# A change to a kernel

A Trainium2 kernel in Tile for eight cores. Each change is traced through the code before it is run; then its result is given, and at the end why.

## The inputs

From the reference program:

~~~python
D_MODEL = 1024
BATCH = 1
SEQ = 1024
DEPTH = 1
GRID_W = 64
CTX_LEN = 256
D_RNN = D_MODEL
LRU_BLOCKS = 8
LRU_BLOCK_W = D_RNN // LRU_BLOCKS
LRU_CONV_W = 4
LRU_CONV_LEFT = 2
LRU_C = 8.0
NA_HEADS = 16
HEAD_DIM = 64
D_ATT = NA_HEADS * HEAD_DIM
NA_ROWS = 8
NA_COLS = 16
ROPE_BASE = 10000.0
D_FF = ((8 * D_MODEL // 3 + 127) // 128) * 128
FFN_CONV_W = 3
FFN_CONV_LEFT = 1
N_MOD = 6
EPS = 1e-6
NEG_INF = -1e30
IN_SPLITS = (D_RNN, D_RNN + D_ATT, D_RNN + 2 * D_ATT, 2 * D_RNN + 2 * D_ATT, 2 * D_RNN + 3 * D_ATT, 2 * D_RNN + 3 * D_ATT + D_MODEL)
IN_COLS = 2 * D_RNN + 3 * D_ATT + 2 * D_MODEL
CTX_KV_COLS = D_RNN + 2 * D_ATT
kernel_name = 'hybrid_rglru_natten_dit_block'
_drawn_inputs = setup_float32
def setup_float32(seed: int = 0) -> dict:
    key = jax.random.key(0)
    ks = jax.random.split(key, 32)
    L = DEPTH
    def nrm(k, shape, scale):
        return jax.random.normal(k, shape, jnp.float32) * scale
    a0 = jax.random.uniform(ks[15], (L, 2, D_RNN), jnp.float32, 0.9, 0.999)
    return {
        'x': nrm(ks[0], (BATCH, SEQ, D_MODEL), 1.0),
        'c': nrm(ks[1], (BATCH, D_MODEL), 1.0),
        'ctx': nrm(ks[2], (BATCH, CTX_LEN, D_MODEL), 1.0),
        'c_ctx': nrm(ks[3], (D_MODEL,), 1.0),
        'w_mod': nrm(ks[4], (L, D_MODEL, N_MOD * D_MODEL), 0.5 * D_MODEL ** -0.5),
        'b_mod': nrm(ks[5], (L, N_MOD * D_MODEL), 0.02),
        'norm_mix_g': 1.0 + nrm(ks[6], (L, D_MODEL), 0.02),
        'norm_ffn_g': 1.0 + nrm(ks[7], (L, D_MODEL), 0.02),
        'w_in': nrm(ks[8], (L, D_MODEL, IN_COLS), D_MODEL ** -0.5),
        'lru_conv_w': nrm(ks[9], (L, LRU_CONV_W, D_RNN), LRU_CONV_W ** -0.5),
        'lru_conv_b': nrm(ks[10], (L, D_RNN), 0.02),
        'lru_wa': nrm(ks[11], (L, 2, LRU_BLOCKS, LRU_BLOCK_W, LRU_BLOCK_W), LRU_BLOCK_W ** -0.5),
        'lru_ba': nrm(ks[12], (L, 2, D_RNN), 0.02),
        'lru_wx': nrm(ks[13], (L, 2, LRU_BLOCKS, LRU_BLOCK_W, LRU_BLOCK_W), LRU_BLOCK_W ** -0.5),
        'lru_bx': nrm(ks[14], (L, 2, D_RNN), 0.02),
        'lru_lambda': jnp.log(a0) - jnp.log1p(-a0),
        'q_norm_g': 1.0 + nrm(ks[16], (L, HEAD_DIM), 0.02),
        'k_norm_g': 1.0 + nrm(ks[17], (L, HEAD_DIM), 0.02),
        'na_rpb': nrm(ks[18], (L, NA_HEADS, 2 * NA_ROWS - 1, 2 * NA_COLS - 1), 0.1),
        'w_rnn_out': nrm(ks[19], (L, D_RNN, D_MODEL), D_RNN ** -0.5),
        'w_na_out': nrm(ks[20], (L, D_ATT, D_MODEL), D_ATT ** -0.5),
        'w_out': nrm(ks[21], (L, D_MODEL, D_MODEL), D_MODEL ** -0.5),
        'w_up': nrm(ks[22], (L, D_MODEL, 2 * D_FF), D_MODEL ** -0.5),
        'ffn_conv_w': nrm(ks[23], (L, FFN_CONV_W, 2 * D_FF), FFN_CONV_W ** -0.5),
        'ffn_conv_b': nrm(ks[24], (L, 2 * D_FF), 0.02),
        'w_down': nrm(ks[25], (L, D_FF, D_MODEL), D_FF ** -0.5),
    }
def setup_float32(seed=0):
    import zlib
    import numpy as np
    out = dict(_drawn_inputs(seed))
    spreads = {}
    factors = {'ctx': 4.167,
     'norm_mix_g': 8.0,
     'norm_ffn_g': 8.0,
     'lru_conv_b': 5.432,
     'lru_ba': 8.0,
     'lru_bx': 8.0,
     'q_norm_g': 8.0,
     'k_norm_g': 8.0,
     'na_rpb': 39.143,
     'ffn_conv_b': 8.0}
    for name, (base, spread) in spreads.items():
        noise = np.random.default_rng([zlib.crc32(name.encode()), seed]).standard_normal(out[name].shape)
        drawn = base * np.exp(spread * noise) if base else spread * noise
        out[name] = __import__('jax').numpy.asarray(drawn.astype(out[name].dtype))
    for name, factor in factors.items():
        out[name] = (out[name] * factor).astype(out[name].dtype)
    return out
def setup_inputs():
    return {k: jnp.asarray(v).astype(jnp.bfloat16) for k, v in setup_float32(0).items()}
~~~

## The kernel

This version passes the check below. Parts that the changes do not touch are left out, as marked.

~~~python
import numpy as np
import ml_dtypes
from concourse import mybir, bass
from concourse.libnrt import get_dma_mask_from_physical, logical_to_physical_core_id, PhysicalAddress
A = mybir.AluOpType
AF = mybir.ActivationFunctionType
AX = mybir.AxisListType
BF = mybir.dt.bfloat16
F32 = mybir.dt.float32
ALL = ("core_a", "core_b", "hbm")
EPS = 1e-6
NWARM = 20
BIG = 1e30
def input_shard_spec():
    return {
        "x": (None, ALL, None),
        "c": (None, ALL),
        "ctx": (None, ALL, None),
        "c_ctx": (ALL,),
        "w_mod": (None, ALL, None),
        "lru_conv_w": (None, None, ALL),
        "lru_conv_b": (None, ALL),
# ... lines 23 to 30 left out
class Mem:
    def __init__(self, pool):
        self.pool = pool
        self.placed = []
        self.plan = {}
    def decl(self, name, shape, dt, t0, t1):
        n = 1
        for s in shape[1:]:
            n *= s
        size = n * (4 if dt == F32 else 2)
        size = (size + 63) // 64 * 64
        self.plan[name] = [shape, dt, size, t0, t1, None]
    def _pack(self, order):
        placed, top = [], 0
        for name in order:
            p = self.plan[name]
            off = 0
            for lo, hi in sorted((o, o + z) for (o, z, u, v) in placed if not (p[4] < u or v < p[3])):
                if off + p[2] <= lo:
                    break
# ... lines 51 to 55 left out
    def solve(self, limit):
# ... lines 57 to 59 left out
        for i in range(400):
            noise = rng.uniform(0.5, 2.0, len(names)) if i else np.ones(len(names))
            dur = 1.0 if i % 2 else 0.0
            key = {n: self.plan[n][2] * z * (1 + dur * (self.plan[n][4] - self.plan[n][3])) for n, z in zip(names, noise)}
# ... lines 64 to 69 left out
    def get(self, name):
        shape, dt, size, t0, t1, off = self.plan[name]
        return self.pool.tile(shape, dt, offset=off, name=name)
def kernel(tc, ins, outs):
    nc = tc.nc
    out = outs[0]
    G = [list(range(8))]
    V, S, P_, T = nc.vector, nc.scalar, nc.gpsimd, nc.tensor
# ... lines 78 to 103 left out
    with tc.sbuf_pool(name="sb", bufs=1) as pool, \
         tc.psum_pool(name="pA", bufs=2) as pA, \
         tc.psum_pool(name="pB", bufs=2) as pB, \
         tc.psum_pool(name="pC", bufs=2) as pC, \
         tc.tile_pool(name="dr", bufs=1, space=bass.MemoryType.DRAM) as dpool:
        M = Mem(pool)
        D = M.decl
        END = 9
# ... lines 112 to 133 left out
        D("xsc", [128, 8, 32], BF, 0, 1)
        D("xla", [128, 8, 4, 128], BF, 0, 1)
        D("xlb", [128, 8, 4, 128], BF, 0, 1)
        D("xlc", [128, 8, 8, 32], BF, 0, 1)
        D("xres", [128, 8, 130], BF, 2.06, 3.3)
        D("mp1", [128, 32], F32, 0, 1)
        D("mg1", [128, 8, 32], F32, 0, 1)
        D("mp2", [128, 48], F32, 2.06, 2.06)
        D("mg2", [128, 8, 48], F32, 2.06, 2.35)
        D("hsel", [128, 2, 8, 8], F32, 2.35, 2.35)
        D("m1", [128, 16, 2], F32, 0, 1)
        D("m2", [128, 32], F32, 1, END)
        D("scx", [128, 8, 2], F32, 0, 1)
        D("scf", [128, 8], F32, 1, END)
        D("mx2h", [128, 8], F32, 1, END)
        D("mx5", [128, 1024], F32, 2.8, END)
        D("diag5", [128, 2, 128], F32, 2.35, 2.8)
        D("onesf", [128, 128], F32, 2.8, 2.8)
        for k in range(8):
            D(f"xm{k}", [128, 1280], BF, 0.6, 2.47)
        for s in range(7):
            D(f"win{s}", [128, 8, 128], BF, 0, 2.47 if s in (3, 5, 6) else 1.5)
        D("xrp", [128, 1286], BF, 0, 1.5)
        D("cdiag", [128, 4, 128], BF, 0.9, 1.5)
        D("xc", [128, 1280], BF, 1, 2.15)
        D("gx", [128, 1024], BF, 2.15, 2.45)
        D("gw", [128, 4, 128], BF, 0, 2.06)
        D("vv", [128, 10, 128], BF, 1, 3)
        D("qp", [128, 1024], BF, 1, 3)
        D("kp", [128, 1280], BF, 1, 3)
        D("qr", [128, 1024], BF, 1, 3)
        D("kr", [128, 1024], BF, 1, 3)
        D("sq", [128, 1280], BF, 1, 1.5)
        D("rs", [128, 1280], F32, 1, 1.5)
        D("uw", [128, 2, 1024], BF, 1, 1.5)
        D("lc", [128, 16], F32, 0.9, 2.7)
        D("mm", [128, 2, 1280], F32, 2.15, 2.45)
        for d in range(2):
            D(f"tr{d}", [128, 1280], F32, 2.0, 2.45)
            D(f"ti{d}", [128, 1280], BF, 2.0, 2.45)
            D(f"a{d}", [128, 1280], F32, 2.15, 2.45)
        D("send1", [128, 8, 3, 130], BF, 0, 3)
        D("recv1", [128, 8, 3, 130], BF, 2.465, 3.5)
# ... lines 177 to 196 left out
        NEARLY = 3
# ... lines 198 to 224 left out
        def g(name):
            if name not in t:
                t[name] = M.get(name)
            return t[name]
        SYNC = mybir.DependencyInfo(mybir.DependencyClass.Sync, mybir.DependencyReason.DATA)
        NOSYNC = mybir.DependencyInfo(mybir.DependencyClass.NoSync, mybir.DependencyReason.DATA)
        def after(inst, *others, sync=True):
            for o in others:
                if o is not None:
                    tc.add_manual_dep(inst.ins, o.ins.name, SYNC if sync else NOSYNC, reason="order")
            return inst
        def ld(out_ap, in_ap, *deps, eng=None):
            return after((eng or nc.sync).dma_start(out=out_ap, in_=in_ap), *deps)
        nc.scalar.preload_act_table_set("natural_log_exp_and_others")
        xt, ct, c2, wm1 = g("xt"), g("ct"), g("c2"), g("wm1")
# ... lines 240 to 244 left out
        ld(wm1[:], ins["w_mod"][0][:, 0:2048])
        pid = nc.sync.partition_id()
        hb = pid & 1
        wv = ins["w_in"][0].rearrange("(k p) (s b c) -> p k s b c", p=128, s=7, b=8)
        def ldwin(s, *deps):
            return ld(g(f"win{s}")[:], wv[:, :, s, bass.ds(pid, 1), :].rearrange("p k b c -> p k (b c)"), *deps)
        ldwin(0)
        ld(ct[:], ins["ctx"][0])
        ident, rotm, blkm, onesm = (consts[:, i] for i in range(4))
        pr0, pr1 = g("pr0"), g("pr1")
        def prow(dst, rows, eng=None):
            r = 0
            for name, n in rows:
                if n:
                    src = ins[name][0]
                    src = src.rearrange("(r c) -> r c", c=128) if len(src.shape) == 1 else src
                    ld(dst[r:r + n, :], src, eng=eng)
                    r += n
                else:
                    src = ins[name][:]
                    ld(dst[r:r + 1, :].rearrange("o (a c) -> o a c", a=2), bass.AP(tensor=src.tensor, offset=src.offset, ap=[[64, 1], [0, 2], [1, 64]]), eng=eng)
                    r += 1
        scr = dpool.tile([1, 1088], BF, name="scr")
# ... lines 268 to 302 left out
        pm = pB.tile([128, 512], F32, name="pb")
        gates = []
        for half in range(2):
            pt1 = pC.tile([128, 512], BF, name="pc")
# ... lines 307 to 321 left out
        pt2 = pC.tile([128, 512], BF, name="pc")
# ... lines 323 to 326 left out
        pc0 = pC.tile([128, 512], BF, name="pc")
# ... lines 328 to 339 left out
        pw = pB.tile([128, 512], F32, name="pb")
        for _ in range(NWARM):
# ... lines 342 to 354 left out
        gw = g("gw")
# ... lines 356 to 375 left out
        V.tensor_tensor(m1[:], m1[:], bmod[:, 0:16].unsqueeze(2).broadcast_to([128, 16, 2]), A.add)
        V.scalar_tensor_tensor(scx[:], m1[:, 8:16], 1.0, gmix.unsqueeze(2).broadcast_to([128, 8, 2]), A.add, A.mult)
        xm = [g(f"xm{k}") for k in range(8)]
        for k in range(8):
            src = xld[k // 4][:, :, k % 4, :]
            dst = xm[k][:, 256:1280].rearrange("p (r c) -> p r c", r=8)
            if k % 4 == 3:
                S.activation(dst, src, AF.Identity, scale=scx[:, k, 0:1], bias=m1[:, k, 0:1])
            else:
                lastxm = V.tensor_scalar(dst, src, scx[:, k, 0:1], m1[:, k, 0:1], A.mult, A.add)
        for k in range(8):
            lastxm = V.tensor_scalar(xm[k][:, 0:256].rearrange("p (r c) -> p r c", r=8), xld[2][:, :, k, :], scx[:, k, 1:2], m1[:, k, 1:2], A.mult, A.add)
        lc = g("lc")
        P_.tensor_scalar(lc[:, 8:9], qg, -0.125, None, A.mult)
        lastpe = [None]
        def proj(s):
            ps = pA.tile([128, 1024], F32, name="pa")
            w = g(f"win{s}")
            for k in range(8):
                for h in range(2):
                    lastpe[0] = T.matmul(ps[:, h * 512:(h + 1) * 512], w[:, k], xm[k][:, 256 + h * 512:256 + (h + 1) * 512], start=k == 0, stop=k == 7)
            return ps
        def projc(s):
            ps = pB.tile([128, 512], F32, name="pb")
            w = g(f"win{s}")
            for k in range(8):
                T.matmul(ps[:, 0:256], w[:, k], xm[k][:, 0:256], start=k == 0, stop=k == 7)
            return ps
        xc = g("xc")
        qp, kp, qr, kr = g("qp"), g("kp"), g("qr"), g("kr")
        last_norm = [None]
        def headnorm(ps, psc, dst, gain):
            sq, rs = g("sq"), g("rs")
            chunks = [(256, 512), (768, 512)] + ([(0, 256)] if psc is not None else [])
            def src(o, n):
                return ps[:, o - 256:o - 256 + n] if o else psc[:, 0:256]
            for o, n in chunks:
                S.activation(sq[:, o:o + n], src(o, n), AF.Square)
            for o, n in chunks:
                pq = pC.tile([128, 512], F32, name="pc")
                T.matmul(pq[:, 0:n], blkm, sq[:, o:o + n], start=True, stop=True)
                S.activation(rs[:, o:o + n], pq[:, 0:n], AF.Ln, bias=eps[:, 0:1])
                last_norm[0] = S.activation(rs[:, o:o + n], rs[:, o:o + n], AF.Exp, scale=-0.5)
            for o, n in chunks:
                od = o if psc is not None else o - 256
                V.scalar_tensor_tensor(dst[:, od:od + n], src(o, n), gain, rs[:, o:o + n], A.mult, A.mult)
                if o:
                    rope(dst[:, od:od + n], kr if psc is not None else qr, o - 256)
        def rope(src, dst, o):
            uw = g("uw")
            sl = slice(o, o + 512)
            V.tensor_tensor(uw[:, 1, sl], src, cs[:, 1, sl], A.mult)
            V.tensor_tensor(uw[:, 0, sl], src, cs[:, 0, sl], A.mult)
            pq = pC.tile([128, 512], F32, name="pc")
            T.matmul(pq[:], rotm, uw[:, 1, sl], start=True, stop=True)
            V.tensor_tensor(dst[:, sl], pq[:], uw[:, 0, sl], A.add)
        ps = proj(0)
        pc1 = pC.tile([128, 512], BF, name="pc")
        after(T.transpose(pc1[:, 0:19], pr1[:], ident[0:19, 0:19]), lastpe[0], sync=False)
        after(V.tensor_copy(par[:, 58:77], pc1[:, 0:19]), lastxm, sync=False)
        z = lc[:, 10:12]
        z2 = lc[:, 12:14]
        V.tensor_scalar(z, lam, -1.0, None, A.mult)
        V.tensor_scalar(z2, lam, -1.0, 0.0, A.mult, A.max)
        V.tensor_tensor(z, z, lam, A.max)
        S.activation(z, z, AF.Exp, scale=-1.0)
        S.activation(z, z, AF.Ln, bias=eps[:, 1:2])
        P_.tensor_tensor(z, z, z2, A.add)
        P_.tensor_scalar(lc[:, 0:2], z, -4.0, None, A.mult)
        P_.tensor_scalar(lc[:, 14:16], z, -8.0, None, A.mult)
        P_.tensor_scalar(lc[:, 4:6], ba, 0.5, None, A.mult)
        P_.tensor_scalar(lc[:, 6:8], bx, 0.5, None, A.mult)
        cdiag = g("cdiag")
        for j in range(4):
            lastcd = P_.tensor_scalar(cdiag[:, j], ident, cw[:, j:j + 1], None, A.mult)
        S.activation(xrp[:, 261:1285], ps[:], AF.Identity)
        ps = projc(0)
        S.activation(xrp[:, 2:258], ps[:, 0:256], AF.Identity)
        psk = proj(1)
        pskc = projc(1)
        headnorm(psk, pskc, kp, kg)
        psq = proj(4)
        headnorm(psq, None, qp, lc[:, 8:9])
        def conv(o, n, base):
            pq = pB.tile([128, 512], F32, name="pb")
            for j in range(4):
                T.matmul(pq[:, 0:n], cdiag[:, j], xrp[:, base + j:base + j + n], start=j == 0, stop=j == 3)
            S.activation(xc[:, o:o + n], pq[:, 0:n], AF.Identity, bias=cb)
        for o, n, base in ((0, 256, 0), (256, 512, 259), (768, 512, 771)):
            conv(o, n, base)
        for h in range(2):
            for a in range(2):
                sl = slice(a * 64, a * 64 + 64)
                sel = P_.affine_select(out=braw[sl, h, :, 16:64], in_=braw[sl, h, :, 16:64], pattern=[[0, 14], [-1, 48]],
                                 compare_op=A.is_ge, fill=BIG, base=55, channel_multiplier=-1)
                after(sel, lastcd, sync=False)
                P_.affine_select(out=braw[sl, h, :, 0:48], in_=braw[sl, h, :, 0:48], pattern=[[0, 14], [1, 48]],
                                 compare_op=A.is_ge, fill=BIG, base=-56, channel_multiplier=1)
        tabs = {}
        for r0, j in ((0, 7), (2, 5), (4, 3), (12, 3), (14, 1)):
            for h in range(2):
                if r0 == 4:
                    tI = g(f"tI{h}")
                    P_.tensor_copy(tI[:, 0:576].rearrange("p (a b) -> p a b", b=64), braw[:, h, 2:11, ::-1])
                    P_.memset(tI[64:128, 0:64], BIG)
                    P_.memset(tI[0:64, 512:576], BIG)
                    P_.memset(tI[:, 576:832], 0.0)
                    for r in (4, 6, 8, 10):
                        tabs[r, h] = tI
                else:
                    tb = g(f"tb{r0}_{h}")
                    P_.tensor_copy(tb[:, 0:512].rearrange("p (a b) -> p a b", b=64), braw[:, h, j - 1:j + 7, ::-1])
                    P_.memset(tb[:, 512:768], 0.0)
                    tabs[r0, h] = tb
        vv = g("vv")
        wv2 = g("win2")
        for tiles in ((0, 1, 2, 3), (8, 9), (4, 5, 6, 7)):
            ps = pB.tile([128, 512], F32, name="pb")
            for i, tt in enumerate(tiles):
                o = 256 + tt * 128 if tt < 8 else (tt - 8) * 128
                for k in range(8):
                    T.matmul(ps[:, i * 128:(i + 1) * 128], xm[k][:, o:o + 128], wv2[:, k], start=k == 0, stop=k == 7)
            S.activation(vv[:, tiles[0]:tiles[0] + len(tiles)], ps[:, 0:128 * len(tiles)].rearrange("p (a b) -> p a b", b=128), AF.Identity)
        chain = [gates[2], gates[2]]
        def paced(out_ap, in_ap):
            i_ = ld(out_ap, in_ap, chain[0])
            chain[0] = chain[1]
            chain[1] = i_
            return i_
        wsq = {}
        for nm, key in (("wr", "w_rnn_out"), ("wn", "w_na_out"), ("wo", "w_out")):
            v_ = ins[key][0].rearrange("(k p) n -> p k n", p=128)
            for i in range(4):
                paced(g(f"{nm}{i}")[:], v_[:, 2 * i:2 * i + 2])
                wsq[nm, 2 * i] = (f"{nm}{i}", 0)
                wsq[nm, 2 * i + 1] = (f"{nm}{i}", 1)
        def wmat(nm, k):
            a, b = wsq[nm, k]
            return g(a)[:, b]
        wuv = ins["w_up"][0].rearrange("(k p) (a h f c) -> p k h a (f c)", p=128, a=2, h=2, f=11)
        def load_wu(j):
            n = 2 if j < 5 else 1
            for a in range(2):
                paced(g(f"wu{j}")[:, :, a, 0:128 * n], wuv[:, :, bass.ds(hb, 1), a, 256 * j:256 * j + 128 * n].rearrange("p k h c -> p k (h c)"))
        gx = g("gx")
        mmt = g("mm")
        keep = {}
        CH = ((0, 256), (256, 512), (768, 512))
        gps = {}
        def gate_pe(d, c):
            o, n = CH[c]
            for wi, which, pp, nm in ((d, 0, pC, "pc"), (2 + d, 1, pB, "pb")):
                pq = pp.tile([128, 512], F32, name=nm)
                T.matmul(pq[:, 0:n], gw[:, wi], xc[:, o:o + n], start=True, stop=True)
                gps[d, c, which] = pq
        def gate_act(d, c):
            o, n = CH[c]
            for which, dst, b in ((0, g(f"tr{d}"), 4 + d), (1, g(f"ti{d}"), 6 + d)):
                i_ = S.activation(dst[:, o:o + n], gps[d, c, which][:, 0:n], AF.Tanh, scale=0.5, bias=lc[:, b:b + 1])
                if d == 0 and c == 0:
                    after(i_, last_norm[0], sync=False)
        def a_act(d):
            S.activation(g(f"a{d}")[:], g(f"tr{d}")[:], AF.Exp, scale=lc[:, d:d + 1], bias=lc[:, d:d + 1])
        def a2_act(d):
            S.activation(mmt[:, d], g(f"tr{d}")[:], AF.Exp, scale=lc[:, 14 + d:15 + d], bias=lc[:, 14 + d:15 + d])
        def clamp(d):
            V.tensor_scalar(mmt[:, d], mmt[:, d], 1.0, None, A.min)
        def tix(d):
            ti = g(f"ti{d}")
            V.scalar_tensor_tensor(ti[:], ti[:], 1.0, xc[:], A.add, A.mult)
        def root(d):
            S.activation(mmt[:, d], mmt[:, d], AF.Sqrt, bias=eps[:, 2:3], scale=-0.25)
            P_.tensor_tensor(mmt[:, d], mmt[:, d], g(f"ti{d}")[:], A.mult)
        def scan(d):
            tr, ti, a_ = g(f"tr{d}"), g(f"ti{d}"), g(f"a{d}")
            b_ = mmt[:, d]
            if d == 0:
                V.tensor_tensor_scan(tr[:], a_[:], b_, 0.0, A.mult, A.add)
            else:
                V.tensor_tensor_scan(tr[:, 0:256][:, ::-1], a_[:, 0:256][:, ::-1], b_[:, 0:256][:, ::-1], 0.0, A.mult, A.add)
                V.tensor_tensor_scan(tr[:, 256:1280][:, ::-1], a_[:, 256:1280][:, ::-1], b_[:, 256:1280][:, ::-1], tr[:, 0:1], A.mult, A.add)
        def yrnn():
            h0, h1 = g("tr0"), g("tr1")
            P_.tensor_tensor(h0[:, 256:1280], h0[:, 256:1280], h1[:, 256:1280], A.add)
            P_.tensor_tensor(send1[:, :, 0, 1:129], h0[:, 256:1280].rearrange("p (a b) -> p a b", a=8), gx[:].rearrange("p (a b) -> p a b", a=8), A.mult)
            P_.tensor_copy(send1[:, 1:8, 0:1, 0:1], send1[:, 0:7, 0:1, 128:129])
            P_.tensor_copy(send1[:, 0:7, 0:1, 129:130], send1[:, 1:8, 0:1, 1:2])
        fps = {}
        def fill_pe(s, h):
            w = g(f"win{s}")
            ps = pC.tile([128, 512], F32, name="pc")
            for k in range(8):
                T.matmul(ps[:], w[:, k], xm[k][:, 256 + h * 512:256 + (h + 1) * 512], start=k == 0, stop=k == 7)
            fps[s, h] = ps
        def fill_out(s, h):
            ps = fps[s, h]
            if s == 3:
                V.tensor_copy(gx[:, h * 512:(h + 1) * 512], ps[:])
            else:
                i = 1 if s == 5 else 2
                S.activation(send1[:, 4 * h:4 * h + 4, i, 1:129], ps[:].rearrange("p (a b) -> p a b", a=4), AF.Tanh, scale=0.5)
        def gelu():
            S.activation(gx[:], gx[:], AF.Gelu_apprx_tanh)
        def gatehalo():
            P_.tensor_copy(send1[:, 1:8, 1:3, 0:1], send1[:, 0:7, 1:3, 128:129])
            P_.tensor_copy(send1[:, 0:7, 1:3, 129:130], send1[:, 1:8, 1:3, 1:2])
        xres, m2 = g("xres"), g("m2")
        def mod2a():
            pm = pC.tile([128, 512], F32, name="pc")
            for b in range(32):
                T.matmul(pm[:, b:b + 1], wm2[:, b * 128:(b + 1) * 128], sc[:, 0:1], start=True, stop=True)
            mp2 = g("mp2")
            V.tensor_copy(mp2[:, 0:32], pm[:, 0:32])
            ptr = pB.tile([128, 1024], BF, name="pb")
            for k in range(8):
# ... lines 591 to 595 left out
            with tc.collective(replica_groups=G, shared_outs=[mg2[:]], sems=1) as cc:
                (r,) = cc.sems
                inc = cc.remote_dma_broadcast_einops(mg2[:], mp2[:], remote_sem=r, repeat="R p f -> S p R f")
                cc.wait_inc(r, inc, acquire=[mg2[:]])
        def mod2b():
            mg2, hsel = g("mg2"), g("hsel")
            V.tensor_reduce(m2[:], mg2[:, :, 0:32].rearrange("p r f -> p f r"), AX.X, A.add)
            V.tensor_tensor(m2[:], m2[:], bmod[:, 16:48], A.add)
            V.tensor_scalar(g("mx2h")[:], m2[:, 0:8], 0.5, None, A.mult)
            V.scalar_tensor_tensor(g("scf")[:], m2[:, 16:24], 1.0, gffn, A.add, A.mult)
            V.tensor_tensor(hsel[:, 0], mg2[:, :, 40:48], hmask[:, 2:10].unsqueeze(2).broadcast_to([128, 8, 8]), A.mult)
            V.tensor_tensor(hsel[:, 1], mg2[:, :, 32:40], hmask[:, 10:18].unsqueeze(2).broadcast_to([128, 8, 8]), A.mult)
            hv = g("diag5")
            for e in range(2):
                V.tensor_reduce(hv[:, 0, e * 8:e * 8 + 8], hsel[:, e].rearrange("p r k -> p k r"), AX.X, A.add)
            P_.tensor_copy(xres[:, :, 0], hv[:, 0, 0:8])
            P_.tensor_copy(xres[:, :, 129], hv[:, 0, 8:16])
        def mod2c():
            onesf, diag5, mx5 = g("onesf"), g("diag5"), g("mx5")
            P_.memset(onesf[:], 1.0)
            for hh in range(2):
                pq = pC.tile([128, 512], F32, name="pc")
                for k in range(4):
                    kk = hh * 4 + k
                    V.tensor_scalar(diag5[:, kk % 2], ident, m2[:, 24 + kk:25 + kk], None, A.mult)
                    T.matmul(pq[:, k * 128:(k + 1) * 128], onesf[:], diag5[:, kk % 2], start=True, stop=True)
                V.tensor_copy(mx5[:, hh * 512:(hh + 1) * 512], pq[:])
            fpar = g("fpar")
            pf = pC.tile([128, 512], BF, name="pc")
# ... lines 625 to 629 left out
        def geo(n):
            i = n // 2
            r0 = 2 * i
            start = min(max(r0 - 4, 0), 8)
            nl = 576 if 4 <= r0 <= 10 else 512
            return i, n % 2, r0, start, nl, nl + 256
        def Sx(n):
            i, h, r0, start, nl, tot = geo(n)
            ps = pA.tile([128, 1024], F32, name="pa")
            hs = slice(64 * h, 64 * h + 64)
            T.matmul(ps[:, 0:512], qr[hs, i * 128:(i + 1) * 128], kr[hs, start * 64:start * 64 + 512], start=True, stop=True)
            if nl > 512:
                T.matmul(ps[:, 512:576], qr[hs, i * 128:(i + 1) * 128], kr[hs, start * 64 + 512:start * 64 + 576], start=True, stop=True)
            T.matmul(ps[:, nl:tot], qp[hs, i * 128:(i + 1) * 128], kp[hs, 0:256], start=True, stop=True)
            st_[n, "s"] = ps
        def TTR(n):
            i, h, r0, start, nl, tot = geo(n)
            V.tensor_tensor_reduce(g(f"sS{n % 3}")[:, 0:tot], st_[n, "s"][:, 0:tot], tabs[r0, h][:, 0:tot], 1.0, BIG, A.add, A.min, ast[:, i, h:h + 1])
        def EXP(n):
            i, h, r0, start, nl, tot = geo(n)
            S.activation(g(f"pP{n % 3}")[:, 0:tot], g(f"sS{n % 3}")[:, 0:tot], AF.Exp, scale=-1.0, bias=ast[:, i, h:h + 1], accum_out=ast[:, i, 2 + h:3 + h])
        def TR(n):
            i, h, r0, start, nl, tot = geo(n)
            pP = g(f"pP{n % 3}")
            ptp = pB.tile([128, 1024], BF, name="pb")
            srcs = [c * 128 for c in range(4)] + [nl, nl + 128]
            for c in range(6):
                T.transpose(ptp[:, c * 128:(c + 1) * 128], pP[:, srcs[c]:srcs[c] + 128], ident)
            if nl > 512:
                T.transpose(ptp[0:64, 768:896], pP[:, 512:576], ident)
            st_[n, "t"] = ptp
        def CP(n):
            i, h, r0, start, nl, tot = geo(n)
            pT, ptp = g(f"pT{n % 3}"), st_[n, "t"]
            if n % 2 and n >= 11:
                S.activation(pT[:, 0:6], ptp[:, 0:768].rearrange("p (a b) -> p a b", b=128), AF.Identity)
            else:
                V.tensor_copy(pT[:, 0:6], ptp[:, 0:768].rearrange("p (a b) -> p a b", b=128))
            if nl > 512:
                V.tensor_copy(pT[0:64, 6], ptp[0:64, 768:896])
        def PV(n):
            i, h, r0, start, nl, tot = geo(n)
            pT = g(f"pT{n % 3}")
            if h == 0:
                st_[i, "o"] = pC.tile([128, 512], F32, name="pc")
            po = st_[i, "o"]
            for _ in range(2):
                T.matmul(po[:, 192:512], ident, consts[:].rearrange("p a b -> p (a b)")[:, 0:320], start=True, stop=True)
            oh = po[:, h * 64:(h + 1) * 64]
            vs = [start // 2 + c for c in range(4)] + [8, 9]
            for c in range(6):
                T.matmul(oh, pT[:, c], vv[:, vs[c], h * 64:(h + 1) * 64], start=c == 0, stop=(c == 5 and nl == 512))
            if nl > 512:
                T.matmul(oh, pT[0:64, 6], vv[0:64, start // 2 + 4, h * 64:(h + 1) * 64], start=False, stop=True)
        def FINa(i):
            po, col = st_[i, "o"], ast[:, i]
            V.reciprocal(col[:, 4:6], col[:, 2:4])
            V.tensor_tensor(oN[:, i % 2].rearrange("p (h d) -> p h d", h=2), po[:, 0:128].rearrange("p (h d) -> p h d", h=2),
                            col[:, 4:6].unsqueeze(2).broadcast_to([128, 2, 64]), A.mult)
        def FINb(i):
            pot = st_[i, "o"][:, 128:192].bitcast(BF)
            T.transpose(pot, oN[:, i % 2], ident)
            V.tensor_copy(send2[:, i, 1:129], pot)
            if i > 0:
                P_.tensor_copy(send2[:, i, 0:1], send2[:, i - 1, 128:129])
                P_.tensor_copy(send2[:, i - 1, 129:130], send2[:, i, 1:2])
        def a2a1():
            recv1 = g("recv1")
            with tc.collective(replica_groups=G, shared_outs=[recv1[:]], sems=1) as cc:
                (r,) = cc.sems
                inc = cc.remote_dma_broadcast_einops(recv1[:].rearrange("p r a c -> p r (a c)"), send1[:].rearrange("p r a c -> p r (a c)"),
                                                     remote_sem=r, rearrange="R p S f -> S p R f")
                cc.wait_inc(r, inc, acquire=[recv1[:]])
            for j in range(3):
                load_wu(j)
        pe_fill = {-1: [(gate_pe, 0, 0)], 0: [(mod2a,), (gate_pe, 0, 1)], 1: [(gate_pe, 0, 2)], 2: [(gate_pe, 1, 0)], 3: [(gate_pe, 1, 1)],
                   4: [(gate_pe, 1, 2)], 5: [(fill_pe, 3, 0)], 6: [(fill_pe, 3, 1)], 8: [(fill_pe, 5, 0)], 9: [(fill_pe, 5, 1)],
                   10: [(fill_pe, 6, 0)], 11: [(fill_pe, 6, 1)]}
        act_fill = {0: [(gate_act, 0, 0)], 1: [(gate_act, 0, 1)], 2: [(gate_act, 0, 2)], 3: [(gate_act, 1, 0)], 4: [(gate_act, 1, 1)],
                    5: [(gate_act, 1, 2), (a2_act, 0)], 6: [(a2_act, 1), (a_act, 0)], 9: [(fill_out, 5, 0)], 10: [(fill_out, 5, 1)],
                    11: [(fill_out, 6, 0)], 12: [(fill_out, 6, 1), (gatehalo,), (a2a1,)]}
        act_late = {7: [(root, 0), (root, 1), (gelu,), (a_act, 1)]}
        dve_early = {6: [(fill_out, 3, 0)], 7: [(clamp, 1), (fill_out, 3, 1)]}
        dve_fill = {3: [(tix, 0)], 5: [(clamp, 0)], 6: [(tix, 1)], 7: [(mod2b,)], 8: [(scan, 0)], 9: [(scan, 1), (yrnn,)]}
        def run(tab, n):
            for f, *args in tab.get(n, ()):
                f(*args)
        with tc.manual_schedule(engines={mybir.EngineType.PE, mybir.EngineType.Activation, mybir.EngineType.DVE}):
            Sx(0)
            Sx(1)
            TTR(0)
            EXP(0)
            run(pe_fill, -1)
            for n in range(17):
                run(act_fill, n)
                run(dve_early, n)
                if n + 1 < 16:
                    TTR(n + 1)
                    EXP(n + 1)
                run(act_late, n)
                if n < 16:
                    TR(n)
                if n >= 3 and n % 2 == 1:
                    FINb((n - 3) // 2)
                if n + 2 < 16:
                    Sx(n + 2)
                if n < 16:
                    CP(n)
                if n >= 1:
                    PV(n - 1)
                if n >= 2 and n % 2 == 0:
                    FINa(n // 2 - 1)
                run(pe_fill, n)
                run(dve_fill, n)
            FINb(7)
        recv1 = g("recv1")
        for j in range(3, 6):
            load_wu(j)
        og = [g("og0"), g("og1")]
        t1 = g("t1")
        for mm in range(4):
            pr = pB.tile([128, 512], F32, name="pb")
            for q in range(2):
                m = 2 * mm + q
                for k in range(8):
                    T.matmul(pr[:, q * 130:(q + 1) * 130], wmat("wr", k)[:, m * 128:(m + 1) * 128], recv1[:, k, 0], start=k == 0, stop=k == 7)
            V.scalar_tensor_tensor(t1[:, 2 * mm:2 * mm + 2], recv1[:, 2 * mm:2 * mm + 2, 1], 1.0, pr[:, 0:260].rearrange("p (a b) -> p a b", a=2), A.add, A.mult)
        mod2c()
        recv2 = g("recv2")
# ... lines 759 to 769 left out
        for mm in range(4):
            pn = pC.tile([128, 512], F32, name="pc")
            for q in range(2):
                m = 2 * mm + q
                for k in range(8):
                    T.matmul(pn[:, q * 130:(q + 1) * 130], wmat("wn", k)[:, m * 128:(m + 1) * 128], recv2[:, k], start=k == 0, stop=k == 7)
            V.scalar_tensor_tensor(t2[:], recv1[:, 2 * mm:2 * mm + 2, 2], 1.0, pn[:, 0:260].rearrange("p (a b) -> p a b", a=2), A.add, A.mult)
            V.tensor_tensor(mgd[:, 2 * mm:2 * mm + 2], t1[:, 2 * mm:2 * mm + 2], t2[:], A.add)
        x1r = g("x1r")
        sq2, rs2, xnc = g("sq2"), g("rs2"), g("xnc")
        xn2, xnp = xnc[:, 0], xnc[:, 1]
        mx2h, scf, fpar = g("mx2h"), g("scf"), g("fpar")
        for m in range(8):
            pr = pB.tile([128, 512], F32, name="pb")
            for k in range(8):
                T.matmul(pr[:, 0:130], wmat("wo", k)[:, m * 128:(m + 1) * 128], mgd[:, k], start=k == 0, stop=k == 7)
            V.scalar_tensor_tensor(x1[:, m], pr[:, 0:130], mx2h[:, m:m + 1], xres[:, m], A.mult, A.add)
            lsq = S.activation(sq2[:, m], x1[:, m], AF.Square)
        pq = pC.tile([128, 512], F32, name="pc")
        for m in range(8):
            T.matmul(pq[:, 0:130], onesm, sq2[:, m], start=m == 0, stop=m == 7)
        after(nc.scalar.preload_act_table_set("natural_log_exp_and_others"), lsq, sync=False)
        S.activation(rs2[:], pq[:, 0:130], AF.Ln, bias=eps[:, 0:1])
        S.activation(rs2[:], rs2[:], AF.Exp, scale=-0.5)
        for m in range(8):
            V.scalar_tensor_tensor(x1r[:, m], x1[:, m], scf[:, m:m + 1], rs2[:], A.mult, A.mult)
            if m % 2:
                V.tensor_scalar(xn2[:, m], x1r[:, m], m2[:, 8 + m:9 + m], None, A.add)
            else:
                S.activation(xn2[:, m], x1r[:, m], AF.Identity, bias=m2[:, 8 + m:9 + m])
            for e in range(2):
                P_.tensor_scalar(xn2[:, m, 129 * e:129 * e + 1], xn2[:, m, 129 * e:129 * e + 1], hmask[:, e:e + 1], None, A.mult)
        x1b, x1t = g("x1b"), g("x1t")
        S.activation(x1b[:], x1[:, :, 1:129], AF.Identity)
        ptx = pB.tile([128, 1024], BF, name="pb")
        for k in range(8):
            T.transpose(ptx[:, k * 128:(k + 1) * 128], x1b[:, k], ident)
        S.activation(x1t[:], ptx[:], AF.Identity)
        prcv, part = g("prcv"), g("part")
        hT = g("hT")
        oo, ofp, x1t, mx5 = g("oo"), g("ofp"), g("x1t"), g("mx5")
        ph_ = logical_to_physical_core_id
        with tc.collective(replica_groups=G, shared_outs=[xnp, prcv[:], og[0][:], og[1][:]], sems=4) as cc:
            def to_partner(dst, src, sem):
                for arm in tc.SwitchCoreId([mybir.EngineType.Pool], n=128):
                    me = arm.logical % 8
                    p1 = PhysicalAddress.from_phys(ph_(arm.logical - me + (me ^ 1)))
                    mk = get_dma_mask_from_physical(arm.pa.phys, p1.phys)
                    n = cc.remote_dma(dst, src, remote_sem=sem, pid=p1.pnc, routing_id=p1.rid, dma_engine_mask=mk)
                    cc.wait_inc(sem, bin(mk).count("1"), acquire=[dst])
            to_partner(xnp, xn2, cc.sems[0])
            NF = 5
            jobs = [(f, 0, 1) for f in range(NF)] + [(f, 1, 1) for f in range(NF)] + [(f, 0, 2) for f in range(NF, 11)]
            for ji, (f, s0, ns) in enumerate(jobs):
# ... lines 824 to 826 left out
                for a in range(2):
                    ph = (pB if a == 0 else pC).tile([128, 512], F32, name="pb" if a == 0 else "pc")
# ... lines 829 to 833 left out
                    fi = f + 11 * a
                    S.activation(cvv, pv[:, :, 0:128], AF.Identity, scale=fpar[:, 0, fi:fi + 1], bias=fpar[:, 3, fi:fi + 1])
                    V.scalar_tensor_tensor(cvv, pv[:, :, 1:129], fpar[:, 1, fi:fi + 1], cvv, A.mult, A.add)
                    V.scalar_tensor_tensor(cvv, pv[:, :, 2:130], fpar[:, 2, fi:fi + 1], cvv, A.mult, A.add)
                    halves.append(cvv)
                sl = g(f"sl{ji % 4}")
                S.activation(sl[:, 0:ns], halves[0], AF.Silu)
                P_.tensor_tensor(hT[:, f, s0:s0 + ns], sl[:, 0:ns], halves[1], A.mult)
            def down(slot, pd, nh, last):
                for f in range(11):
                    T.matmul(pd[:, nh * 512:nh * 512 + 512], hT[:, f, slot], g(f"wd{f // 2}")[:, f % 2, nh * 512:nh * 512 + 512],
                             start=f == 0, stop=last and f == 10)
            pd = pA.tile([128, 1024], F32, name="pa")
            down(1, pd, 0, True)
# ... lines 848 to 852 left out
            pd = pA.tile([128, 1024], F32, name="pa")
# ... lines 854 to 876 left out
~~~

## The check

Each version is built for the chip and then run in the instruction-level simulator with its race detector on. The run must end, and the outputs must be finite and agree with the reference within bounds. A version can fail by a data race, a semaphore race, a deadlock, NaN or inf, wrong values, a read of memory that it has not written, or a refusal by the build. The simulator fills memory that was never written with NaN and refuses most reads of bytes that still belong to an earlier tile. Tile gives a tile its slot at its first write; tiles of one tag take their slots in the order in which the code first writes them, while other ready work may be reordered; a deadlock over slots is found when the kernel is built. The race detector takes semaphore waits and drains, with what follows from them, as order. Queue order serves between TensorE's matmuls and transposes, except in the row-tile case below; on another engine it does not order a compute instruction's write after an earlier compute instruction's read, whatever the distance. It also counts as data races, when nothing orders them, two engines on one PSUM bank and 32-partition quadrant, reads included; two matmuls from different row tiles of one tiling mode into one bank and quadrant; and two Pool instructions in which different Q7 cores both read or both write the same 16 partitions, the cores being counted from each operand's start partition. A wait on an engine's compute instruction covers its earlier compute instructions. Most reads of SBUF or PSUM bytes last written under another tensor's name are refused, padding included.

## Change 1, to the kernel above

~~~diff
--- before.py
+++ after.py
@@ -152,7 +152,7 @@
         for k in range(8):
             D(f"xm{k}", [128, 1280], BF, 0.6, 2.47)
         for s in range(7):
-            D(f"win{s}", [128, 8, 128], BF, 0, 2.47 if s in (3, 5, 6) else 1.5)
+            D(f"win{s}", [128, 8, 128], BF, 0, 2.47 if s in (3, 5, 6) else 2.12 if s == 2 else 1.5)
         D("xrp", [128, 1286], BF, 0, 1.5)
         D("cdiag", [128, 4, 128], BF, 0.9, 1.5)
         D("xc", [128, 1280], BF, 1, 2.15)
@@ -487,15 +487,19 @@
                     P_.tensor_copy(tb[:, 0:512].rearrange("p (a b) -> p a b", b=64), braw[:, h, j - 1:j + 7, ::-1])
                     P_.memset(tb[:, 512:768], 0.0)
                     tabs[r0, h] = tb
+        fps = {}
         vv = g("vv")
         wv2 = g("win2")
-        for tiles in ((0, 1, 2, 3), (8, 9), (4, 5, 6, 7)):
+        def vproj(*tiles):
             ps = pB.tile([128, 512], F32, name="pb")
             for i, tt in enumerate(tiles):
                 o = 256 + tt * 128 if tt < 8 else (tt - 8) * 128
                 for k in range(8):
                     T.matmul(ps[:, i * 128:(i + 1) * 128], xm[k][:, o:o + 128], wv2[:, k], start=k == 0, stop=k == 7)
-            S.activation(vv[:, tiles[0]:tiles[0] + len(tiles)], ps[:, 0:128 * len(tiles)].rearrange("p (a b) -> p a b", b=128), AF.Identity)
+            fps["v", tiles[0]] = ps, len(tiles)
+        def vout(t0):
+            ps, nt = fps["v", t0]
+            V.tensor_copy(vv[:, t0:t0 + nt], ps[:, 0:128 * nt].rearrange("p (a b) -> p a b", b=128))
         chain = [gates[2], gates[2]]
         def paced(out_ap, in_ap):
             i_ = ld(out_ap, in_ap, chain[0])
@@ -522,18 +526,17 @@
         keep = {}
         CH = ((0, 256), (256, 512), (768, 512))
         gps = {}
-        def gate_pe(d, c):
+        def gate_pe(d, c, which):
             o, n = CH[c]
-            for wi, which, pp, nm in ((d, 0, pC, "pc"), (2 + d, 1, pB, "pb")):
-                pq = pp.tile([128, 512], F32, name=nm)
-                T.matmul(pq[:, 0:n], gw[:, wi], xc[:, o:o + n], start=True, stop=True)
-                gps[d, c, which] = pq
-        def gate_act(d, c):
+            pq = pB.tile([128, 512], F32, name="pb")
+            T.matmul(pq[:, 0:n], gw[:, d + 2 * which], xc[:, o:o + n], start=True, stop=True)
+            gps[d, c, which] = pq
+        def gate_act(d, c, which):
             o, n = CH[c]
-            for which, dst, b in ((0, g(f"tr{d}"), 4 + d), (1, g(f"ti{d}"), 6 + d)):
-                i_ = S.activation(dst[:, o:o + n], gps[d, c, which][:, 0:n], AF.Tanh, scale=0.5, bias=lc[:, b:b + 1])
-                if d == 0 and c == 0:
-                    after(i_, last_norm[0], sync=False)
+            dst, b = (g(f"ti{d}"), 6 + d) if which else (g(f"tr{d}"), 4 + d)
+            i_ = S.activation(dst[:, o:o + n], gps[d, c, which][:, 0:n], AF.Tanh, scale=0.5, bias=lc[:, b:b + 1])
+            if d == 0 and c == 0 and not which:
+                after(i_, last_norm[0], sync=False)
         def a_act(d):
             S.activation(g(f"a{d}")[:], g(f"tr{d}")[:], AF.Exp, scale=lc[:, d:d + 1], bias=lc[:, d:d + 1])
         def a2_act(d):
@@ -560,13 +563,12 @@
             P_.tensor_tensor(send1[:, :, 0, 1:129], h0[:, 256:1280].rearrange("p (a b) -> p a b", a=8), gx[:].rearrange("p (a b) -> p a b", a=8), A.mult)
             P_.tensor_copy(send1[:, 1:8, 0:1, 0:1], send1[:, 0:7, 0:1, 128:129])
             P_.tensor_copy(send1[:, 0:7, 0:1, 129:130], send1[:, 1:8, 0:1, 1:2])
-        fps = {}
-        def fill_pe(s, h):
+        def fill_pe(s, h, k0, k1):
             w = g(f"win{s}")
-            ps = pC.tile([128, 512], F32, name="pc")
-            for k in range(8):
-                T.matmul(ps[:], w[:, k], xm[k][:, 256 + h * 512:256 + (h + 1) * 512], start=k == 0, stop=k == 7)
-            fps[s, h] = ps
+            if k0 == 0:
+                fps[s, h] = pC.tile([128, 512], F32, name="pc")
+            for k in range(k0, k1):
+                T.matmul(fps[s, h][:], w[:, k], xm[k][:, 256 + h * 512:256 + (h + 1) * 512], start=k == 0, stop=k == 7)
         def fill_out(s, h):
             ps = fps[s, h]
             if s == 3:
@@ -673,7 +675,7 @@
             if h == 0:
                 st_[i, "o"] = pC.tile([128, 512], F32, name="pc")
             po = st_[i, "o"]
-            for _ in range(2):
+            for _ in range(WARM.get(n, 0)):
                 T.matmul(po[:, 192:512], ident, consts[:].rearrange("p a b -> p (a b)")[:, 0:320], start=True, stop=True)
             oh = po[:, h * 64:(h + 1) * 64]
             vs = [start // 2 + c for c in range(4)] + [8, 9]
@@ -702,15 +704,37 @@
                 cc.wait_inc(r, inc, acquire=[recv1[:]])
             for j in range(3):
                 load_wu(j)
-        pe_fill = {-1: [(gate_pe, 0, 0)], 0: [(mod2a,), (gate_pe, 0, 1)], 1: [(gate_pe, 0, 2)], 2: [(gate_pe, 1, 0)], 3: [(gate_pe, 1, 1)],
-                   4: [(gate_pe, 1, 2)], 5: [(fill_pe, 3, 0)], 6: [(fill_pe, 3, 1)], 8: [(fill_pe, 5, 0)], 9: [(fill_pe, 5, 1)],
-                   10: [(fill_pe, 6, 0)], 11: [(fill_pe, 6, 1)]}
-        act_fill = {0: [(gate_act, 0, 0)], 1: [(gate_act, 0, 1)], 2: [(gate_act, 0, 2)], 3: [(gate_act, 1, 0)], 4: [(gate_act, 1, 1)],
-                    5: [(gate_act, 1, 2), (a2_act, 0)], 6: [(a2_act, 1), (a_act, 0)], 9: [(fill_out, 5, 0)], 10: [(fill_out, 5, 1)],
-                    11: [(fill_out, 6, 0)], 12: [(fill_out, 6, 1), (gatehalo,), (a2a1,)]}
+        WARM = {n: 2 for n in range(12, 16)}
+        pe_mid = {c + 3 * d: [(gate_pe, d, c, 0)] for d in range(2) for c in range(3)}
+        pe_fill = {c + 3 * d: [(gate_pe, d, c, 1)] for d in range(2) for c in range(3)}
+        act_mid = {c + 3 * d: [(gate_act, d, c, 0)] for d in range(2) for c in range(3)}
+        act_fill = {c + 3 * d + 1: [(gate_act, d, c, 1)] for d in range(2) for c in range(3)}
+        def add(tab, n, *items):
+            tab.setdefault(n, []).extend(items)
+        add(pe_fill, -1, (vproj, 0, 1, 2, 3), (vproj, 8, 9))
+        add(pe_fill, 0, (mod2a,))
+        add(pe_fill, 2, (vproj, 4, 5, 6, 7))
+        add(pe_fill, 1, (fill_pe, 3, 0, 0, 4))
+        add(pe_fill, 3, (fill_pe, 3, 0, 4, 8))
+        add(pe_fill, 4, (fill_pe, 3, 1, 0, 4))
+        add(pe_fill, 5, (fill_pe, 3, 1, 4, 8))
+        add(pe_fill, 6, (fill_pe, 5, 0, 0, 4))
+        add(pe_fill, 7, (fill_pe, 5, 0, 4, 8))
+        add(pe_fill, 8, (fill_pe, 5, 1, 0, 8))
+        add(pe_fill, 9, (fill_pe, 6, 0, 0, 4))
+        add(pe_fill, 10, (fill_pe, 6, 0, 4, 8))
+        add(pe_fill, 11, (fill_pe, 6, 1, 0, 4))
+        add(pe_fill, 12, (fill_pe, 6, 1, 4, 8))
+        add(act_fill, 4, (a2_act, 0))
+        add(act_fill, 6, (a2_act, 1), (a_act, 0))
+        add(act_fill, 8, (fill_out, 5, 0))
+        add(act_fill, 9, (fill_out, 5, 1))
+        add(act_fill, 11, (fill_out, 6, 0))
+        add(act_fill, 13, (fill_out, 6, 1), (gatehalo,), (a2a1,))
+        dve_mid = {0: [(vout, 0), (vout, 8)], 3: [(vout, 4)]}
         act_late = {7: [(root, 0), (root, 1), (gelu,), (a_act, 1)]}
-        dve_early = {6: [(fill_out, 3, 0)], 7: [(clamp, 1), (fill_out, 3, 1)]}
-        dve_fill = {3: [(tix, 0)], 5: [(clamp, 0)], 6: [(tix, 1)], 7: [(mod2b,)], 8: [(scan, 0)], 9: [(scan, 1), (yrnn,)]}
+        dve_early = {4: [(fill_out, 3, 0)], 6: [(fill_out, 3, 1)], 7: [(clamp, 1)]}
+        dve_fill = {3: [(tix, 0)], 4: [(clamp, 0)], 6: [(tix, 1)], 7: [(mod2b,)], 8: [(scan, 0)], 9: [(scan, 1), (yrnn,)]}
         def run(tab, n):
             for f, *args in tab.get(n, ()):
                 f(*args)
@@ -729,6 +753,9 @@
                 run(act_late, n)
                 if n < 16:
                     TR(n)
+                run(pe_mid, n)
+                run(act_mid, n)
+                run(dve_mid, n)
                 if n >= 3 and n % 2 == 1:
                     FINb((n - 3) // 2)
                 if n + 2 < 16:
~~~

### Trace

1. The hunks, in the diff's order.
 - `D("win2")`: its life end moves from 1.5 to 2.12 (2048 bytes per partition).
 - The V projection becomes `vproj` (PE, tag `pb`) and `vout` (copy into `vv`, now on VectorE). `fps` is created earlier.
 - `gate_pe` and `gate_act` take `which`, one `pb` tile per call. Formerly one tile was `pc` and the other `pb`.
 - `fill_pe` takes `k0, k1`, so one `pc` tile is accumulated over two calls.
 - The filler matmuls on `po[:, 192:512]` run only for n in 12..15.
 - The tables are rebuilt, with `pe_mid`, `act_mid` and `dve_mid` run after `TR(n)`.

2. The tables by number. `pe_mid[0..5]` holds gates (0,0) to (1,2) with which=0, and `pe_fill[0..5]` holds which=1. `act_mid[0..5]` reads which=0 in the same trip; `act_fill[1..6]` reads which=1 one trip later. `setdefault(n, []).extend` appends, so `pe_fill[0]` is gate then `mod2a`, `pe_fill[2]` is gate then `vproj(4..7)`, and `act_fill[4]` is gate_act(1,0,1) then `a2_act(0)`. Each of the twelve gates and six fills is produced once and read once.

3. Is there a slot cycle in `pb` (two slots)? First-write order is v0, v8, ptp0, g000, g001, ptr, ptp1, g010, g011, ptp2, g020, g021, v4, ptp3, g100, g101, and so on.
 - Trip 0: ptp0 needs v0's slot, but `vout(0)` is written after `TR(0)`. DVE order is TTR(0), TTR(1), vout(0), vout(8), CP(0). TTR(1) needs `Sx(1)`, and vout needs vproj; both lie before `TR(0)` on PE. The release therefore does not depend on the waiting instruction.
 - g000 takes v8's slot after vout(8). g001 takes ptp0's after `CP(0)`, which needs only TR(0). ptr takes g000's after act_mid(0), whose ACT predecessor EXP(1) needs TTR(1).
 - Trip 1: ptp1 needs g001 freed by act_fill(1), the first ACT item of the trip. g010 needs ptr freed inside `mod2a`; that reader is left out, but it belongs to trip 0.

4. Middle trips of `pb`. Trip 2: ptp2 follows g010 (act_mid(1)); g020 follows g011 (act_fill(2)); g021 follows CP(2); v4 follows g020 (act_mid(2)). Trip 3: ptp3 follows g021 (act_fill(3)); g100 needs v4, freed by `vout(4)`, again later in the text. DVE reaches it after TTR(4), which needs `Sx(4)` from trip 2. FINb(0)'s transpose stands after g100 on PE, and its copy stands after vout(4) on DVE, so no loop forms. g101 then follows CP(3). Trip 5 ends the gates, and g121 is freed at act_fill(6), before TR(6)'s need can bind.

5. `pc` (two slots). Order: pm, po0 (trip 1), f30 (1), po1 (3), f31 (4), po2 (5), f50 (6), po3 (7), f51 (8), po4 and f60 (9), po5 and f61 (11), po6 (13), po7 (15). Each `po` needs the previous one freed, and `FINb((n - 3) // 2)` runs in the same odd trip before `PV(n - 1)`. The other slot: f30 is finished in trip 3 and read in dve_early(4), before f31 is first written in trip 4. f31 is finished in trip 5 and read in dve_early(6), before f50. f50: 6 to 7, read act_fill(8). f51: trip 8, read act_fill(9). f60: 9 to 10, read act_fill(11). f61: 11 to 12, read act_fill(13). Two live tiles at most.

6. Does splitting an accumulation over trips lose the partial sum? The Trainium skill on PSUM says that a first matmul's flag clears the bits of its whole bank on the quadrants written. Between k=3 and k=4 the other matmuls write other tiles, and each live tile has its own bank. k=0 alone carries `start`, k=7 alone `stop`. The sum survives.

7. Data order of `vv`. PV(0..3) use start 0: tiles 0..3, 8 and 9, written by vout(0) and vout(8) in trip 0, ahead of PV(0) in trip 1. PV(4) is the first with `nl` 576 and reads tile 4; it runs in trip 5, after vout(4) in trip 3. `V.tensor_copy` from fp32 PSUM to bf16 SBUF is legal for VectorE.

8. The other consumers. tix(0) in dve_fill(3) follows gate_act(0,2,1) in act_fill(3). a2_act(0) in act_fill(4) follows gate_act(0,2,0) in act_mid(2). clamp(0) comes later in trip 4. a2_act(1) and tix(1) in trip 6 follow act_mid(5) and act_fill(6). gelu in trip 7 follows fill_out(3,1) in trip 6. gatehalo and a2a1 in trip 13 follow fill_out(6,1). yrnn is in trip 9 as before. All are traced writer before reader.

9. The filler matmuls removed. They wrote columns 192:512 of `po`; FINa reads 0:128 and FINb reads 128:192, which it transposes into first. Nothing reads the dropped columns. The head groups carry their own `start`.

10. Lives against offsets. `win2` is last read by `vproj(4..7)` in trip 2. Its end of 2.12 permits sharing with `gx`, `mm` and `a0`/`a1` (2.15). `gx` is first written in trip 4, `mm` in trip 4 and `a0` in trip 6, all after. `tr`/`ti` begin at 2.0, so they cannot share with it.

11. Is another life now out of step? `gw` ends at 2.06, and `gate_pe(1, 2, 1)` reads `gw` in trip 5. `gx` (from 2.15) is now written by fill_out(3,0) in dve_early(4), and `mm` by a2_act(0) in act_fill(4). Formerly the last gate was in trip 4, with mm in trip 5 and gx in trip 6. So the declared times no longer match: if `_pack` put `gx` or `mm` over `gw`, the write would wait on PE; with `gx`, PE's f31 meanwhile waits on fill_out(3,0), a build deadlock.

12. Does that sharing happen? `_pack` and `solve` are partly left out, so offsets cannot be formed. What shows is first fit: `gw` is 1024 bytes and must find a column free over all of 0 to 2.06. Columns low enough for `mm` (10240 bytes) compete with the [0, 1] tiles such as `xla` and `xlb` (8192 each), which would block `gw` there. An overlap is possible but not shown. `xc` ends at 2.15, inclusive against `gx` and `mm`, so tix(1) in trip 6 is safe.

13. Space: 2048 bytes for a longer life only; the total cannot be formed, and the solver tries 400 orders. recv1 (2.465) cannot overlay `xm` or the late `win` tiles (2.47), so moving a2a1 to trip 13 with the last fill in trip 12 keeps its order.

14. Weighing. No slot cycle, missing writer or illegal operand follows from the printed lines. The riskiest new access is the read of `gw` in trip 5 after `gx` and `mm` are written in trip 4; it fails only if the unseen placement overlays them, as a deadlock. For the slots, the riskiest is TR(0) waiting on vout(0), closed by the DVE order TTR(1), vout(0). The forecast is a pass, with that placement as the reserve.

Verdict before the run: it passes the check (chance of passing: 73 in 100).

### Result

The version passed the check.

## Why change 1 passed

A near version deadlocked:

~~~text
concourse.bass_interp.DeadlockException: Deadlock detected!
Tile tr0_658 (needed by I-659, InstActivation from kernel.py::533) is waiting for a slot of tag 'offset=102656 bytes=5120 bufs=1 align_bytes=32' of pool 'sb' (bufs=1); live tiles on the bytes of that tag's free slots: win2_272.
Tile pb_702 (needed by I-703, InstMatmult from kernel.py::590) is waiting for a slot of tag 'pb' (without tag= or offset=, a tile's tag is its name) of pool 'pB' (bufs=2); all of that tag's slots are held by pb_656, pb_665.
If the tiles on a line above must be live at the same time, raise bufs= for their tag or give some of them another tag.
[cut]
~~~

From that version to this one:

~~~diff
--- before.py
+++ after.py
@@ -153,5 +153,5 @@
             D(f"xm{k}", [128, 1280], BF, 0.6, 2.47)
         for s in range(7):
-            D(f"win{s}", [128, 8, 128], BF, 0, 2.47 if s in (3, 5, 6) else 1.5)
+            D(f"win{s}", [128, 8, 128], BF, 0, 2.47 if s in (3, 5, 6) else 2.12 if s == 2 else 1.5)
         D("xrp", [128, 1286], BF, 0, 1.5)
         D("cdiag", [128, 4, 128], BF, 0.9, 1.5)
@@ -488,4 +488,5 @@
                     P_.memset(tb[:, 512:768], 0.0)
                     tabs[r0, h] = tb
+        fps = {}
         vv = g("vv")
         wv2 = g("win2")
@@ -496,5 +497,8 @@
                 for k in range(8):
                     T.matmul(ps[:, i * 128:(i + 1) * 128], xm[k][:, o:o + 128], wv2[:, k], start=k == 0, stop=k == 7)
-            V.tensor_copy(vv[:, tiles[0]:tiles[0] + len(tiles)], ps[:, 0:128 * len(tiles)].rearrange("p (a b) -> p a b", b=128))
+            fps["v", tiles[0]] = ps, len(tiles)
+        def vout(t0):
+            ps, nt = fps["v", t0]
+            V.tensor_copy(vv[:, t0:t0 + nt], ps[:, 0:128 * nt].rearrange("p (a b) -> p a b", b=128))
         chain = [gates[2], gates[2]]
         def paced(out_ap, in_ap):
@@ -560,5 +564,4 @@
             P_.tensor_copy(send1[:, 1:8, 0:1, 0:1], send1[:, 0:7, 0:1, 128:129])
             P_.tensor_copy(send1[:, 0:7, 0:1, 129:130], send1[:, 1:8, 0:1, 1:2])
-        fps = {}
         def fill_pe(s, h, k0, k1):
             w = g(f"win{s}")
@@ -729,4 +732,5 @@
         add(act_fill, 11, (fill_out, 6, 0))
         add(act_fill, 13, (fill_out, 6, 1), (gatehalo,), (a2a1,))
+        dve_mid = {0: [(vout, 0), (vout, 8)], 3: [(vout, 4)]}
         act_late = {7: [(root, 0), (root, 1), (gelu,), (a_act, 1)]}
         dve_early = {4: [(fill_out, 3, 0)], 6: [(fill_out, 3, 1)], 7: [(clamp, 1)]}
@@ -752,4 +756,5 @@
                 run(pe_mid, n)
                 run(act_mid, n)
+                run(dve_mid, n)
                 if n >= 3 and n % 2 == 1:
                     FINb((n - 3) // 2)
~~~

The most fragile place is the life of `win2`. Change 1 moves its last read, `vproj(4..7)`, from before the loop into `pe_fill[2]`, while `gate_act(0, 0, 0)` first writes `tr0` in trip 0. In `_pack` two tiles may share bytes only when `p[4] < u or v < p[3]`. `tr0` is declared from 2.0, so ending `win2` at 2.12 makes the lives overlap and forbids sharing.

The near version kept 1.5. Its message shows the result: `tr0_658`, needed by activation I-659, waits for bytes on which `win2_272` is live. `pb_702`, needed by a matmul, waits while `pb_656` and `pb_665` hold both slots. Likely these two are the trip 0 gate tiles and `pb_702` is the `ptr` of `mod2a`. The loop is then: the activation cannot free its gate tile until `win2` is released; `win2` needs `vproj(4..7)`; that stands behind the blocked matmul on PE.

The deciding rule comes from the code's packing test and from the message. Before change 1 the whole V projection stood ahead of the scheduled loop, so an end of 1.5 was honest. Moving the copies to `dve_mid` also differs, but the message does not implicate it. The deadlock was found at build, so that version gave no program.

On a chip. No chip run of this version is shown, and a pass in the simulator leaves that open.

The trace in hindsight. The forecast was right. Step 10 decided it: "`tr`/`ti` begin at 2.0, so they cannot share with it" is the very pair the near version's message names. Steps 3 and 4 order the `pb` tiles consistently with the message. Step 14 ranked `gw` as the riskiest, although the near run points to `win2` against `tr0`. Steps 11 and 12 rested on `_pack` and `solve`, partly left out, and on a guess about where `gw` lands; the pass settles that no deadlock follows from `gx` or `mm` against `gw` in this build. It does not show which offsets were chosen.

To carry over. To carry over is this: when a read of a tile with a declared life is moved later in a scheduled loop, compare its new last trip with the first write of every tile whose declared life starts after the old end, and where that write can come before the moved read, extend the life to that start or past it.
